# Raw weight buffers in the column-pair phase: released after the low-part matmuls and counted on one semaphore for every quad

A Trainium2 kernel in raw Bass, reviewed for correctness before it was run.

## The reference

~~~python
import math
import jax, jax.numpy as jnp
from jax import lax
import numpy as np
D_MODEL = 4096
BATCH = 1
SEQ = 256
DEPTH = 1
MLA_HEADS = 16
Q_LORA_RANK = 1024
KV_LORA_RANK = 512
QK_NOPE_DIM = 128
QK_ROPE_DIM = 64
QK_HEAD_DIM = QK_NOPE_DIM + QK_ROPE_DIM
V_HEAD_DIM = 128
MLA_WIDTH = MLA_HEADS * V_HEAD_DIM
ROPE_THETA = 10000.0
Q_BLOCK = 128
DIL_GROUPS = ((128, 1), (512, 4), (2048, 16))
N_DIL_GROUPS = 3
DSWA_HEADS_PER_GROUP = 8
DSWA_HEADS = N_DIL_GROUPS * DSWA_HEADS_PER_GROUP
DSWA_HEAD_DIM = 128
DSWA_QKV_WIDTH = DSWA_HEADS * DSWA_HEAD_DIM
DSWA_WIDTH = DSWA_HEADS_PER_GROUP * DSWA_HEAD_DIM
REL_BUCKETS = 32
REL_MAX_DISTANCE = 1024
DEEPNORM_ALPHA = (2.0 * DEPTH) ** 0.25
DEEPNORM_BETA = (8.0 * DEPTH) ** -0.25
LN_EPS = 1e-5
RMS_EPS = 1e-6
NEG_INF = -1e30
IN_SPLITS = (
    Q_LORA_RANK,
    KV_LORA_RANK + QK_ROPE_DIM,
    DSWA_QKV_WIDTH,
    DSWA_QKV_WIDTH,
    DSWA_QKV_WIDTH,
    MLA_WIDTH,
    DSWA_WIDTH,
    D_MODEL,
    D_MODEL,
)
IN_WIDTH = sum(IN_SPLITS)
IN_OFFSETS = tuple(int(v) for v in np.cumsum(IN_SPLITS)[:-1])
DSWA_V_START = IN_OFFSETS[3]
DSWA_V_END = IN_OFFSETS[4]
kernel_name = "hybrid_mla_dilated_window_encoder_layer"
def layer_norm(x, g, b):
    xf = x.astype(jnp.float32)
    mu = jnp.mean(xf, axis=-1, keepdims=True)
    xc = xf - mu
    var = jnp.mean(xc * xc, axis=-1, keepdims=True)
    return (xc * lax.rsqrt(var + LN_EPS) * g.astype(jnp.float32) + b.astype(jnp.float32)).astype(x.dtype)
def rms_norm(x, g):
    xf = x.astype(jnp.float32)
    y = xf * lax.rsqrt(jnp.mean(xf * xf, axis=-1, keepdims=True) + RMS_EPS)
    return (y * g.astype(jnp.float32)).astype(x.dtype)
def rope(t, cos, sin):
    half = t.shape[-1] // 2
    t1 = t[..., :half].astype(jnp.float32)
    t2 = t[..., half:].astype(jnp.float32)
    return jnp.concatenate([t1 * cos - t2 * sin, t2 * cos + t1 * sin], axis=-1).astype(t.dtype)
def t5_bucket(rel):
    nb = REL_BUCKETS // 2
    max_exact = nb // 2
    n = jnp.abs(rel)
    nf = jnp.maximum(n, 1).astype(jnp.float32)
    large = max_exact + (jnp.log(nf / max_exact) / math.log(REL_MAX_DISTANCE / max_exact)
                         * (nb - max_exact)).astype(jnp.int32)
    large = jnp.minimum(large, nb - 1)
    return jnp.where(rel > 0, nb, 0) + jnp.where(n < max_exact, n, large)
def mla_attention(q_a, kv_a, q_a_norm_g, w_q_b, kv_a_norm_g, w_kv_b):
    B, S, _ = q_a.shape
    q = (rms_norm(q_a, q_a_norm_g) @ w_q_b).reshape(B, S, MLA_HEADS, QK_HEAD_DIM)
    q_nope, q_pe = q[..., :QK_NOPE_DIM], q[..., QK_NOPE_DIM:]
    c_kv, k_pe = kv_a[..., :KV_LORA_RANK], kv_a[..., KV_LORA_RANK:]
    kv = (rms_norm(c_kv, kv_a_norm_g) @ w_kv_b).reshape(B, S, MLA_HEADS, QK_NOPE_DIM + V_HEAD_DIM)
    k_nope, v = kv[..., :QK_NOPE_DIM], kv[..., QK_NOPE_DIM:]
    pos = jnp.arange(S, dtype=jnp.float32)
    inv_freq = 1.0 / (ROPE_THETA ** (jnp.arange(0, QK_ROPE_DIM, 2, dtype=jnp.float32) / QK_ROPE_DIM))
    ang = pos[:, None] * inv_freq[None, :]
    cos, sin = jnp.cos(ang), jnp.sin(ang)
    q_pe = rope(q_pe, cos[None, :, None, :], sin[None, :, None, :])
    k_pe = rope(k_pe, cos[None], sin[None])
    scale = QK_HEAD_DIM ** -0.5
    n_blk = S // Q_BLOCK
    def to_blocks(t):
        return jnp.moveaxis(t.reshape(B, n_blk, Q_BLOCK, t.shape[2], t.shape[3]), 1, 0)
    def attend(blk):
        qn_b, qp_b = blk
        s = (jnp.einsum('bqhd,bkhd->bhqk', qn_b, k_nope)
             + jnp.einsum('bqhd,bkd->bhqk', qp_b, k_pe)).astype(jnp.float32) * scale
        p = jax.nn.softmax(s, axis=-1)
        return jnp.einsum('bhqk,bkhd->bqhd', p.astype(v.dtype), v)
    o = lax.map(attend, (to_blocks(q_nope), to_blocks(q_pe)))
    return jnp.moveaxis(o, 0, 1).reshape(B, S, MLA_WIDTH)
def dilated_band_attention(q, k, v, bias_tab, window, dil):
    B, S, H, Dh = q.shape
    half = window // (2 * dil)
    L = -(-S // (half * dil)) * half
    nb = L // half
    Sp = L * dil
    pad = ((0, 0), (0, Sp - S), (0, 0), (0, 0))
    def to_res(t):
        return jnp.pad(t, pad).reshape(B, L, dil, H, Dh).transpose(0, 2, 1, 3, 4)
    def band(t):
        widths = [(0, 0), (0, 0), (half, half)] + [(0, 0)] * (t.ndim - 3)
        tb = jnp.pad(t, widths).reshape(t.shape[:2] + (nb + 2, half) + t.shape[3:])
        return jnp.concatenate([tb[:, :, :-2], tb[:, :, 1:-1], tb[:, :, 2:]], axis=3)
    qr = to_res(q).reshape(B, dil, nb, half, H, Dh)
    kb = band(to_res(k))
    vb = band(to_res(v))
    valid = (jnp.arange(Sp) < S).reshape(L, dil).T[None]
    kvalid = band(valid)
    steps = jnp.arange(3 * half)[None, :] - half - jnp.arange(half)[:, None]
    in_band = jnp.abs(steps) <= half
    bias = jnp.transpose(bias_tab[t5_bucket(steps * dil)], (2, 0, 1)).astype(jnp.float32)
    s = jnp.einsum('brnqhd,brnkhd->brnhqk', qr, kb).astype(jnp.float32) * (Dh ** -0.5) + bias
    mask = in_band & kvalid[:, :, :, None, None, :]
    s = jnp.where(mask, s, NEG_INF)
    m = jnp.max(s, axis=-1, keepdims=True)
    p = jnp.exp(s - m)
    den = jnp.sum(p, axis=-1, keepdims=True)
    o = jnp.einsum('brnhqk,brnkhd->brnqhd', (p / den).astype(v.dtype), vb)
    lse = (m + jnp.log(den))[..., 0]
    o = o.reshape(B, dil, L, H, Dh).transpose(0, 2, 1, 3, 4).reshape(B, Sp, H, Dh)[:, :S]
    lse = lse.transpose(0, 1, 2, 4, 3).reshape(B, dil, L, H).transpose(0, 2, 1, 3).reshape(B, Sp, H)[:, :S]
    return o, lse
def dilated_mixture(dq, dk, dv, rel_bias):
    B, S, _ = dq.shape
    q = dq.reshape(B, S, DSWA_HEADS, DSWA_HEAD_DIM)
    k = dk.reshape(B, S, DSWA_HEADS, DSWA_HEAD_DIM)
    v = dv.reshape(B, S, DSWA_HEADS, DSWA_HEAD_DIM)
    outs, lses = [], []
    for g, (window, dil) in enumerate(DIL_GROUPS):
        hs = slice(g * DSWA_HEADS_PER_GROUP, (g + 1) * DSWA_HEADS_PER_GROUP)
        o, lse = dilated_band_attention(q[:, :, hs], k[:, :, hs], v[:, :, hs], rel_bias[:, hs], window, dil)
        outs.append(o)
        lses.append(lse)
    w = jax.nn.softmax(jnp.stack(lses, axis=0), axis=0)
    mix = jnp.sum(w[..., None] * jnp.stack(outs, axis=0).astype(jnp.float32), axis=0)
    return mix.astype(dq.dtype).reshape(B, S, DSWA_WIDTH)
def setup_inputs(seed: int = 0) -> dict:
    key = jax.random.key(seed)
    ks = jax.random.split(key, 16)
    f32 = jnp.float32
    x = jax.random.normal(ks[0], (BATCH, SEQ, D_MODEL), f32)
    emb_ln_g = 1.0 + 0.02 * jax.random.normal(ks[1], (D_MODEL,), f32)
    emb_ln_b = 0.02 * jax.random.normal(ks[2], (D_MODEL,), f32)
    rel_bias = 0.5 * jax.random.normal(ks[3], (REL_BUCKETS, DSWA_HEADS), f32)
    col_scale = jnp.ones((IN_WIDTH,), f32).at[DSWA_V_START:DSWA_V_END].set(DEEPNORM_BETA)
    w_in = jax.random.normal(ks[4], (DEPTH, D_MODEL, IN_WIDTH), f32) * (D_MODEL ** -0.5) * col_scale
    q_a_norm_g = 1.0 + 0.02 * jax.random.normal(ks[5], (DEPTH, Q_LORA_RANK), f32)
    w_q_b = jax.random.normal(ks[6], (DEPTH, Q_LORA_RANK, MLA_HEADS * QK_HEAD_DIM), f32) * (Q_LORA_RANK ** -0.5)
    kv_a_norm_g = 1.0 + 0.02 * jax.random.normal(ks[7], (DEPTH, KV_LORA_RANK), f32)
    kv_col_scale = jnp.tile(jnp.concatenate([jnp.ones((QK_NOPE_DIM,), f32),
                                             jnp.full((V_HEAD_DIM,), DEEPNORM_BETA, f32)]), MLA_HEADS)
    w_kv_b = (jax.random.normal(ks[8], (DEPTH, KV_LORA_RANK, MLA_HEADS * (QK_NOPE_DIM + V_HEAD_DIM)), f32)
              * (KV_LORA_RANK ** -0.5) * kv_col_scale)
    w_o_mla = jax.random.normal(ks[9], (DEPTH, MLA_WIDTH, D_MODEL), f32) * (MLA_WIDTH ** -0.5) * DEEPNORM_BETA
    w_o_dswa = jax.random.normal(ks[10], (DEPTH, DSWA_WIDTH, D_MODEL), f32) * (DSWA_WIDTH ** -0.5) * DEEPNORM_BETA
    w_out = jax.random.normal(ks[11], (DEPTH, D_MODEL, D_MODEL), f32) * (D_MODEL ** -0.5) * DEEPNORM_BETA
    ln_g = 1.0 + 0.02 * jax.random.normal(ks[12], (DEPTH, D_MODEL), f32)
    ln_b = 0.02 * jax.random.normal(ks[13], (DEPTH, D_MODEL), f32)
    return {"x": x, "emb_ln_g": emb_ln_g, "emb_ln_b": emb_ln_b, "rel_bias": rel_bias,
            "w_in": w_in, "q_a_norm_g": q_a_norm_g, "w_q_b": w_q_b, "kv_a_norm_g": kv_a_norm_g,
            "w_kv_b": w_kv_b, "w_o_mla": w_o_mla, "w_o_dswa": w_o_dswa, "w_out": w_out,
            "ln_g": ln_g, "ln_b": ln_b}
def reference(x, emb_ln_g, emb_ln_b, rel_bias, w_in, q_a_norm_g, w_q_b, kv_a_norm_g,
              w_kv_b, w_o_mla, w_o_dswa, w_out, ln_g, ln_b):
    h = layer_norm(x, emb_ln_g, emb_ln_b)
    for l in range(DEPTH):
        proj = h @ w_in[l]
        q_a, kv_a, dq, dk, dv, g_mla, g_dswa, r_mla, r_dswa = jnp.split(proj, IN_OFFSETS, axis=-1)
        a = mla_attention(q_a, kv_a, q_a_norm_g[l], w_q_b[l], kv_a_norm_g[l], w_kv_b[l])
        y_mla = (a * jax.nn.silu(g_mla)) @ w_o_mla[l]
        b = dilated_mixture(dq, dk, dv, rel_bias)
        y_dswa = (b * jax.nn.silu(g_dswa)) @ w_o_dswa[l]
        merged = jax.nn.sigmoid(r_mla) * y_mla + jax.nn.sigmoid(r_dswa) * y_dswa
        out = merged @ w_out[l]
        h = layer_norm(DEEPNORM_ALPHA * h + out, ln_g[l], ln_b[l])
    return h
_drawn_inputs = setup_inputs
def setup_inputs(seed=0):
    import zlib
    import numpy as np
    out = dict(_drawn_inputs(seed))
    spreads = {}
    factors = {'emb_ln_g': 2.775,
     'emb_ln_b': 2.823,
     'rel_bias': 8.0,
     'w_in': 4.713,
     'q_a_norm_g': 8.0,
     'w_q_b': 8.0,
     'kv_a_norm_g': 8.0,
     'w_kv_b': 7.679,
     'w_o_mla': 8.0,
     'w_o_dswa': 7.627,
     'w_out': 5.752,
     'ln_g': 2.875,
     'ln_b': 2.879}
    for name, (base, spread) in spreads.items():
        noise = np.random.default_rng([zlib.crc32(name.encode()), seed]).standard_normal(out[name].shape)
        drawn = base * np.exp(spread * noise) if base else spread * noise
        out[name] = __import__('jax').numpy.asarray(drawn.astype(out[name].dtype))
    for name, factor in factors.items():
        out[name] = (out[name] * factor).astype(out[name].dtype)
    return out
~~~

## The kernel before

This version passed the check below.

Parts that the change does not touch are left out, as marked.

~~~python
import numpy as np
from contextlib import ExitStack, contextmanager
import concourse.bass as bass
from concourse import mybir
F32 = mybir.dt.float32
F32R = mybir.dt.float32r
ALU = mybir.AluOpType
ACT = mybir.ActivationFunctionType
AX = mybir.AxisListType
P = 128
D = 4096
SEQ = 256
TT = SEQ // P
Q_RANK, KV_RANK = 1024, 512
MLA_HEADS, NOPE, ROPE, HD = 16, 128, 64, 128
QHD = NOPE + ROPE
MLA_W = MLA_HEADS * HD
GROUPS = ((128, 1), (512, 4), (2048, 16))
NG, GH = len(GROUPS), 8
DS_W = GH * HD
QKV_W = NG * DS_W
BUCKETS, MAX_DIST = 32, 1024
ALPHA = 2.0 ** 0.25
LN_EPS, RMS_EPS, NEG = 1e-5, 1e-6, -1e30
MLA_SCALE, DS_SCALE = QHD ** -0.5, HD ** -0.5
COL_QA = 0
COL_KVA = COL_QA + Q_RANK
COL_DQ = COL_KVA + KV_RANK + ROPE
COL_DK = COL_DQ + QKV_W
COL_DV = COL_DK + QKV_W
COL_GM = COL_DV + QKV_W
COL_GD = COL_GM + MLA_W
COL_RM = COL_GD + DS_W
COL_RD = COL_RM + D
RES, LEN = TT, P
NDR, NDL = 2 * RES - 1, 2 * LEN - 1
ROWLEN = NDR * NDL
PITCH = 768
CW = 512
RING = 4
XPARTS = D // CW
AHEAD = 3
Z_CUTS = (0, 2, 4, 8, 16, 24, 32)
WARM = 3
KT = D // P
QUAD = CW // HD
UNIT_Q = 2 * QHD
KV_PAIRS, OTHER_PAIRS, GATE_PAIRS = 6, 2, 7
PAIRS = KV_PAIRS + OTHER_PAIRS + GATE_PAIRS
QUADS = KT // 2
BLOCK_COLS = [COL_DK + CW * n for n in range(2 * KV_PAIRS)] + [COL_GM + CW, COL_GM + 2 * CW, COL_GM + 3 * CW, COL_RD + 7 * CW] \
    + [COL_RM + CW + CW * n for n in range(2 * GATE_PAIRS)]
K_BLOCK, V_BLOCK, GM_BLOCK = 0, KV_PAIRS, 2 * KV_PAIRS
RM_BLOCK = GM_BLOCK + 2 * OTHER_PAIRS
RD_BLOCKS = [RM_BLOCK + GATE_PAIRS + n for n in range(GATE_PAIRS)] + [GM_BLOCK + 3]
SEVEN = tuple(range(2, QUADS - 1, 2))
NQ = PAIRS * QUADS
RAWS, HIS = 4, 3
def is_seven(g):
    return g % QUADS in SEVEN
def hi_buffer(g):
    return 0 if g == 0 else (g + 1) % HIS
def sevens_before(g):
    return sum(is_seven(n) for n in range(g))
def splits_before(g):
    return g + sevens_before(g)
def pair_loads(p):
    return [(0, 2, BLOCK_COLS[2 * p])] if BLOCK_COLS[2 * p + 1] == BLOCK_COLS[2 * p] + CW else \
        [(i, 1, BLOCK_COLS[2 * p + i]) for i in range(2)]
def quad_arrivals(g):
    return 16 * sum(len(pair_loads(n // QUADS)) for n in range(g % RAWS, g + 1, RAWS))
def gated_pieces(p):
    if p < KV_PAIRS + OTHER_PAIRS - 1:
# ... lines 74 to 86 left out
def bucket_table():
# ... lines 88 to 95 left out
    table[b, np.arange(rel.size)] = 1.0
    for g, (window, dil) in enumerate(GROUPS):
        ok = (n % dil == 0) & (n <= window // 2)
        table[BUCKETS + g] = np.where(ok, 0.0, NEG)
# ... lines 100 to 155 left out
SECTIONS, NSLOTS, NCHUNKS = sections()
SEC = {s.name: s for s in SECTIONS}
# ... lines 158 to 166 left out
def slots_of(section):
    n = 0
    for ci, c in enumerate(section.chunks):
        for j in range(c.slots):
            yield c, ci, j, n
# ... lines 172 to 187 left out
VECTOR_STEPS = {"mla": 3, "dswa": 36, "out": 8}
POOL_STEPS = {"mla": 2}
T_STEPS = (("qa0", 6), ("qa0", 10), ("qa0", 14), ("kva0", 4), ("kva0", 8), ("kva0", 12), ("kva1", 12))
LAST_BLOCKS = D // CW
LAST_STORES = tuple((t, first, n) for t in range(TT) for first, n in ((0, 1), (1, 2), (3, 2), (5, 2), (7, 1)))
ROWS_LO = 32
ROWS = ROWS_LO + 3
def z_piece_of(k):
    return [n for n, end in enumerate(Z_CUTS[1:]) if k < end][0]
def bias_dmas(head):
    return TT if head < QUAD else 1
def bias_arrivals(head):
    return 16 * sum(bias_dmas(n) for n in range(head + 1) if n % 2 == head % 2)
def program(nc, x, emb_g, emb_b, rel_bias, w_in, qa_g, w_qb, kva_g, w_kvb, w_om, w_od, w_out, ln_g, ln_b, out):
# ... lines 202 to 205 left out
    blocks_d = nc.dram_tensor("pair_blocks", (2 * PAIRS, P, TT, CW), F32).ap()
    bias_rows_d = nc.dram_tensor("bias_rows", (NG * GH, PITCH), F32).ap()
    with ExitStack() as ctx:
        K = 1024
        base = (nc.sbuf_base + 31) // 32 * 32
        OPER = base
        RINGS = OPER + 64 * K
        R_A = RINGS + 48 * K
        R_B = R_A + 32 * K
        R_C = R_B + 16 * K
        SMALL = R_C + 32 * K
        def sb(name, at_, shape, dt=F32):
            return nc.alloc_sbuf_tensor_at(name, shape, dt, offset=at_).ap()
        oper_hi = sb("oper_hi", OPER, [P, KT, SEQ], F32R)
        oper_lo = sb("oper_lo", OPER + 32 * K, [P, KT, SEQ], F32R)
        w_raw = sb("w_raw", RINGS, [P, RING, 2 * CW])
        w_hi = sb("w_hi", RINGS + 16 * K, [P, RING, 2 * CW], F32R)
# ... lines 223 to 229 left out
        relb = sb("relb", R_B + 8 * K, [BUCKETS + NG, NG * GH])
        t_hi = sb("t_hi", R_A, [P, len(SEVEN), 4, P], F32R)
        t_lo = sb("t_lo", R_A + 14 * K, [P, len(SEVEN), 4, P], F32R)
        h_pair = sb("h_pair", R_A + 28 * K, [P, 2, SEQ])
        t_val = sb("t_val", R_A + 30 * K, [P, 4, P])
        q_raw = [sb(f"q_raw{n}", at_, [P, 4, CW]) for n, at_ in enumerate((R_B, R_B + 8 * K, RINGS + 32 * K, RINGS + 40 * K))]
        q_low = [sb(f"q_low{n}", at_, [P, 4, CW], F32R) for n, at_ in enumerate((R_B, R_B + 8 * K, RINGS + 32 * K, RINGS + 40 * K))]
        q_hi = [sb(f"q_hi{n}", at_, [P, 7, CW], F32R) for n, at_ in enumerate((R_C, RINGS, RINGS + 14 * K))]
        q_sum = [sb(f"q_sum{n}", R_C + 32 * K + 3328 + n * 6 * K, [P, 3, CW]) for n in range(2)]
        q_sum_low = [sb(f"q_sum_low{n}", R_C + 32 * K + 3328 + n * 6 * K, [P, 3, CW], F32R) for n in range(2)]
# ... lines 240 to 268 left out
        NV = 2 * KT + Q_RANK // P + KV_RANK // P
# ... lines 270 to 277 left out
        TAIL = o + 3328
# ... lines 279 to 306 left out
        acc = [ctx.enter_context(nc.psum_tensor(f"acc{n}", [P, TT, CW], F32)) for n in range(2)]
        BK = [ctx.enter_context(nc.psum_tensor(f"bank{n}", [P, CW], F32)) for n in range(4)]
        bA, bB, bC, bD = BK
        def sem(name):
            return ctx.enter_context(nc.semaphore(name))
# ... lines 312 to 334 left out
        (r_sig, merged, mT_ps, m_hi, m_lo, h_done, ln_zeroed, ln_raw_loaded, ln_hi, ln_lo,
         last_ps, last_taken, shift_ready, shift_ps, shift_rows_ready, offsets_ps, y_done, stored) = (
            sem(n) for n in ("r_sig", "merged", "mT_ps", "m_hi", "m_lo", "h_done",
                             "ln_zeroed", "ln_raw_loaded", "ln_hi", "ln_lo", "last_ps", "last_taken", "shift_ready", "shift_ps",
                             "shift_rows_ready", "offsets_ps", "y_done", "stored"))
        q_loaded = [sem(f"q_loaded{n}") for n in range(RAWS)]
        (t_step, t_made, t_hi_ready, t_lo_ready, sum_step, sums_ready, q_hi_ready, q_lo_ready, quad_done, p1_out, u_done, c_done,
         c_gated, blocks_stored, fourth_stored, raw_free, sig_m_loaded, sig_d_loaded) = (
            sem(n) for n in ("t_step", "t_made", "t_hi_ready", "t_lo_ready", "sum_step", "sums_ready", "q_hi_ready", "q_lo_ready",
                             "quad_done", "p1_out", "u_done", "c_done", "c_gated", "blocks_stored", "fourth_stored", "raw_free",
                             "sig_m_loaded", "sig_d_loaded"))
        emb_loaded, x_again, ln_g_loaded = ([sem(f"{name}{n}") for n in range(2)] for name in ("emb_loaded", "x_again", "ln_g_loaded"))
        x_rows = x[0].rearrange("(p t) d -> p t d", t=TT)
        out_rows = out[0].rearrange("(p t) d -> p t d", t=TT)
        weights = {"in": w_in[0], "qb": w_qb[0], "kvb": w_kvb[0], "om": w_om[0], "od": w_od[0], "out": w_out[0]}
        left = {"h": (oper_hi, oper_lo), "qa": (qa_hi, qa_lo), "kva": (kva_hi, kva_lo), "am": (am_hi, am_lo),
                "b": (b_hi, b_lo)}
        block = ctx.enter_context(nc.Block())
        def tok(t):
            return slice(t * P, (t + 1) * P)
        def offsets(t, n):
            return (acc[0][:, 0, :], acc[0][:, 1, :], bA[:, :], bB[:, :], bC[:, :], acc[1][:, 0, :], acc[1][:, 1, :])[(t * LAST_BLOCKS + n) % 7]
        def store(engine, t, first, n):
            cols = slice(first * CW, (first + n) * CW)
            engine.wait_ge(y_done, t * LAST_BLOCKS + first + n)
            engine.dma_start(out_rows[:, t, cols], resid[:, t, cols]).then_inc(stored, 16)
        side_banks = [b[:, :] for b in BK]
        acc_banks = [acc[n][:, t, :] for n in range(2) for t in range(TT)]
        def direct_banks(p):
            return side_banks if p % 2 == 0 else acc_banks
        def mixed_banks(p):
            return direct_banks(p + 1)
        def slot_index(section, i, n):
            return at(i, section.per_slot, section.slot0 + n)
        def chunk_index(section, i, ci):
            return at(i, section.per_chunk, section.chunk0 + ci)
        def wait_slot_done(engine, section, i, n):
            engine.wait_ge(slot_done, at(i, section.per_slot, section.slot0 + n + 1))
        def wait_before_rewrite(engine, semaphore, section, i, n):
            if i is not None or section.slot0 + n >= RING:
                engine.wait_ge(semaphore, at(i, section.per_slot, section.slot0 + n - RING + 1))
        def merge_block(i, c):
            return 0 if i is not None else {"yd6": 6, "yd_last": 7}[c.side]
        def merged_tiles(i, c, j):
            return bass.ds(i * 4 + 2 * (j - 2), 2) if i is not None else slice(4 * merge_block(i, c) + 2 * (j - 2), 4 * merge_block(i, c) + 2 * (j - 1))
        def chunk_ahead(si, n):
            s = SECTIONS[si]
            if n < s.per_slot:
                return [c for c, ci, j, m in slots_of(s) if m == n][0]
            if si + 1 == len(SECTIONS) or s.name == "start":
                return None
            c = SECTIONS[si + 1].chunks[0]
            assert s.turns is None or (c.kt, c.width) == (s.chunks[0].kt, s.chunks[0].width)
            return c
        @block.sync
        def _(sp):
            for n in range(XPARTS):
                cols = slice(n * D // XPARTS, (n + 1) * D // XPARTS)
                sp.dma_start(x_sb[:, :, cols], x_rows[:, :, cols]).then_inc(x_loaded[n], 16)
            sp.wait_ge(x_loaded[XPARTS - 4], 16)
            def quad_loads():
                for g in range(NQ):
                    p, q = g // QUADS, g % QUADS
                    if g == 0:
                        sp.wait_ge(rows_stored, 16)
                    elif g in (2, 3):
                        sp.wait_ge(slot_done, SEC["start"].per_slot - (2 if g == 2 else 0))
                    elif g >= RAWS and is_seven(g - RAWS):
                        sp.wait_ge(raw_free, sevens_before(g - RAWS) + 1)
                    elif g >= RAWS:
                        sp.wait_ge(quad_done, g - RAWS + 1)
                    for i, n, col in pair_loads(p):
                        rows = w_in[0][2 * q * P:(2 * q + 2) * P, col:col + n * CW]
                        sp.dma_start(q_raw[g % RAWS].rearrange("p (a i) n -> p a (i n)", a=2)[:, :, i * CW:(i + n) * CW],
                                     rows.rearrange("(a p) n -> p a n", p=P)).then_inc(q_loaded[g % RAWS], 16)
                sp.wait_ge(quad_done, NQ - 2)
            for s in SECTIONS:
                if s.name == "gates":
                    quad_loads()
                with turns(nc, sp, s) as i:
                    first = [c.col if i is None else sp.snap(i * c.per + c.col) for c in s.chunks]
                    bare = [m for c, _, j, m in slots_of(s) if i is not None and j == 0 and c.col == 0]
                    for c, ci, j, n in slots_of(s):
                        if n not in bare:
                            wait_before_rewrite(sp, w_lo_ready, s, i, n + 1 if n + 1 in bare else n)
                        if s.name == "gates" and n == 3:
                            sp.wait_ge(quad_done, NQ - 1)
                        rows = weights[c.w][j * c.kt * P:(j + 1) * c.kt * P]
                        cols = rows[:, bass.ds(first[ci], c.width)]
                        ring = w_raw[:, n % RING, 0:c.kt * c.width].rearrange("p (a n) -> p a n", a=c.kt)
                        sp.dma_start(ring, cols.rearrange("(a p) n -> p a n", p=P)).then_inc(w_loaded[n % RING], 16)
            for piece in LAST_STORES[0::2]:
                store(sp, *piece)
            sp.wait_ge(stored, 16 * len(LAST_STORES))
        @block.tensor
        def _(pe):
            def product(s, i, c, ci, j, n):
                if j == 0 and (i is not None or s.chunk0 + ci >= 2):
                    pe.wait_ge(acc_free, at(i, s.per_chunk, s.chunk0 + ci - 1))
                pe.wait_ge(w_lo_ready, at(i, s.per_slot, s.slot0 + n + 1))
                hi, lo = left[c.left]
                result = acc[(s.chunk0 + ci) % 2]
                for a in range(c.kt):
                    k = j * c.kt + a
                    first, last = k == 0, k == c.slots * c.kt - 1
                    wh = w_hi[:, n % RING, a * c.width:(a + 1) * c.width]
                    wl = w_lo[:, n % RING, a * c.width:(a + 1) * c.width]
                    for t in range(TT):
                        y = result[:, t, 0:c.width]
                        pe.matmul(y, hi[:, k, tok(t)], wh, start=first, stop=False)
                        pe.matmul(y, hi[:, k, tok(t)], wl, start=False, stop=False)
                        ins = pe.matmul(y, lo[:, k, tok(t)], wh, start=False, stop=last)
                ins.then_inc(slot_done, 1)
            def three(y, hi, lo, wh, wl, start, stop):
                pe.matmul(y, hi, wh, start=start, stop=False)
                pe.matmul(y, hi, wl, start=False, stop=False)
                return pe.matmul(y, lo, wh, start=False, stop=stop)
            def direct_quad(p, q):
                g = p * QUADS + q
                raw_lo, hi = q_low[g % RAWS], q_hi[hi_buffer(g)]
                banks = direct_banks(p)
                pe.wait_ge(q_lo_ready, splits_before(g + 1))
                for i in range(2):
                    for t in range(TT):
                        if q == 0 and p:
                            if i == 0 and t == 0:
                                pe.wait_ge(p1_out, p)
                            else:
                                pe.wait_ge(u_done, 4 * (p - 1) + (1 if i == 0 else 2 if t == 0 else 4))
                        for a in range(2):
                            k = 2 * q + a
                            ins = three(banks[2 * i + t], oper_hi[:, k, tok(t)], oper_lo[:, k, tok(t)], hi[:, 2 * a + i, :],
                                        raw_lo[:, 2 * a + i, :], q == 0 and a == 0, q == QUADS - 1 and a == 1)
                ins.then_inc(quad_done, 1)
            def seven_quad(p, q):
                g, n = p * QUADS + q, SEVEN.index(q)
                raw_lo, hi = q_low[g % RAWS], q_hi[hi_buffer(g)]
                sum_lo = q_sum_low[sevens_before(g) % 2]
                first, last = n == 0, n == len(SEVEN) - 1
                p2, p3, p4, x = direct_banks(p)
                p1, p6, p7, p5 = mixed_banks(p)
                if p == 0 and first:
                    pe.wait_ge(acc_free, 4)
                    pe.wait_ge(t_lo_ready, len(SEVEN))
                elif first:
                    pe.wait_ge(c_done, 4 * p)
                k1, k2 = 2 * q, 2 * q + 1
                pe.wait_ge(q_lo_ready, splits_before(g) + 1)
                three(p1, oper_hi[:, k1, tok(0)], oper_lo[:, k1, tok(0)], hi[:, 0, :], raw_lo[:, 0, :], first, last)
                three(p3, oper_hi[:, k2, tok(1)], oper_lo[:, k2, tok(1)], hi[:, 1, :], raw_lo[:, 1, :], False, False)
                three(p2, oper_hi[:, k2, tok(0)], oper_lo[:, k2, tok(0)], hi[:, 2, :], raw_lo[:, 2, :], False, False)
                three(p4, t_hi[:, n, 3, :], t_lo[:, n, 3, :], hi[:, 3, :], raw_lo[:, 3, :], False, False).then_inc(raw_free, 1)
                pe.wait_ge(q_lo_ready, splits_before(g) + 2)
                three(p5, t_hi[:, n, 0, :], t_lo[:, n, 0, :], hi[:, 4, :], sum_lo[:, 0, :], first, last)
                three(p7, t_hi[:, n, 1, :], t_lo[:, n, 1, :], hi[:, 5, :], sum_lo[:, 1, :], first, last)
                three(p6, t_hi[:, n, 2, :], t_lo[:, n, 2, :], hi[:, 6, :], sum_lo[:, 2, :], first, last).then_inc(quad_done, 1)
            def column_pairs():
                pe.wait_ge(nT_val, KV_RANK // P)
                pe.wait_ge(kpe_lo_ready, 1)
                for p in range(PAIRS):
                    for q in range(QUADS):
                        if q in SEVEN:
                            seven_quad(p, q)
                        else:
                            direct_quad(p, q)
                pe.wait_ge(p1_out, PAIRS)
                pe.wait_ge(u_done, 4 * PAIRS)
            def last_slots(s, j0):
                for t in range(TT):
                    for j in range(j0, KT // 2):
                        if t == 0:
                            pe.wait_ge(w_lo_ready, s.slot0 + j + 1)
                        for a in range(2):
                            k, y = 2 * j + a, acc[1][:, t, :]
                            wh = w_hi[:, j % RING, a * CW:(a + 1) * CW]
                            wl = w_lo[:, j % RING, a * CW:(a + 1) * CW]
                            pe.matmul(y, oper_hi[:, k, tok(t)], wh, start=False, stop=False)
                            pe.matmul(y, oper_hi[:, k, tok(t)], wl, start=False, stop=False)
                            ins = pe.matmul(y, oper_lo[:, k, tok(t)], wh, start=False, stop=k == KT - 1)
                    ins.then_inc(last_ps, 1)
            def hT_pair(b):
                pe.wait_ge(z_ready, TT * (z_piece_of(2 * b + 1) + 1))
                if b >= 4:
                    pe.wait_ge(hT_val, 2 * (b - 4) + 2)
                for a in range(2):
                    k = 2 * b + a
                    for t in range(TT):
                        ins = pe.transpose(BK[b % 4][:, a * SEQ + t * P:a * SEQ + (t + 1) * P],
                                           x_sb[:, t, k * P:(k + 1) * P], ident)
                ins.then_inc(hT_ps, 1)
            def first_product(j, c):
                if j == 0:
                    hT_pair(0)
                    hT_pair(1)
                pe.wait_ge(hT_hi, 2 * j + 2)
                pe.wait_ge(w_lo_ready, j + 1)
                wh, wl = ([w[:, j % RING, a * CW:(a + 1) * CW] for a in range(2)] for w in (w_hi, w_lo))
                for a in range(2):
                    for t in range(TT):
                        y, k = acc[0][:, t, :], 2 * j + a
                        pe.matmul(y, oper_hi[:, k, tok(t)], wh[a], start=k == 0, stop=False)
                        pe.matmul(y, oper_hi[:, k, tok(t)], wl[a], start=False, stop=False)
                if j + 2 < KT // 2:
                    hT_pair(j + 2)
                pe.wait_ge(hT_lo, 2 * j + 2)
                for a in range(2):
                    for t in range(TT):
                        y, k = acc[0][:, t, :], 2 * j + a
                        ins = pe.matmul(y, oper_lo[:, k, tok(t)], wh[a], start=False, stop=k == KT - 1)
                ins.then_inc(slot_done, 1)
            def bias_rows():
# ... lines 546 to 561 left out
            def mla_side(step, unit1, head1, chunks):
# ... lines 563 to 577 left out
                elif step == 3:
                    pe.wait_ge(qk_lo_ready, unit1)
                    for hh, bank in ((0, bD), (1, bA)):
                        for t in range(TT):
                            y = bank[:, t * SEQ:(t + 1) * SEQ]
                            pe.matmul(y, qn_hi[:, hh, tok(t)], kn_hi[:, hh, :], start=True, stop=False)
                            pe.matmul(y, qn_hi[:, hh, tok(t)], kn_lo[:, hh, :], start=False, stop=False)
                            pe.matmul(y, qn_lo[:, hh, tok(t)], kn_hi[:, hh, :], start=False, stop=False)
                            pe.matmul(y, qp_hi[:, hh, tok(t)], kpeT[:, :], start=False, stop=False)
                            ins = pe.matmul(y, qp_lo[:, hh, tok(t)], kpeT[:, :], start=False, stop=True)
                        ins.then_inc(scores, 1)
                elif step == 5:
# ... lines 590 to 596 left out
                elif step == 6:
                    for hh, ready in ((0, probsT0), (1, probsT1)):
                        pe.wait_ge(ready, unit1)
                        for t in range(TT):
                            for kt in range(TT):
                                ins = pe.matmul(bD[:, (2 * hh + t) * HD:(2 * hh + t + 1) * HD], probsT[:, hh, kt, tok(t)],
                                                v_sb[:, kt, hh, :], start=kt == 0, stop=kt == TT - 1)
                    ins.then_inc(o_ps, 1)
# ... lines 605 to 610 left out
            def heads_T(g, i, free):
                pe.wait_ge(acc_free, free)
                pe.wait_ge(dk_loaded, at(i, 16 * NG, 16 * (g + 1)))
                for n, (src, bank) in enumerate(((dk_sb, bA), (dk_sb, bB), (a_sb, bC), (a_sb, bD))):
                    for hh in range(2):
                        for t in range(TT):
# ... lines 617 to 620 left out
            def att(g, i, j, free):
# ... lines 622 to 625 left out
                for h in range(QUAD):
                    if j == 3 * h + 3:
# ... lines 628 to 631 left out
                        for t in range(TT):
                            keys = dkT[:, h, :] if g == 0 else dkT[:, h, tok(t)]
                            ins = pe.matmul(bank[:, t * kw:(t + 1) * kw], dqT[:, h, tok(t)], keys, start=True, stop=True)
                        ins.then_inc(dscores, 1)
                    if j == 3 * h + 5:
# ... lines 637 to 653 left out
            def side(s, i, c, ci, j):
                if c.side == "qa0" and j == 2:
                    bias_rows()
                elif c.side == "kva1":
# ... lines 658 to 663 left out
                    if j == 8:
                        pe.wait_ge(kpe_roped, 1)
                        for t in range(TT):
                            ins = pe.transpose(bC[0:ROPE, tok(t)], kva_sb[:, t, KV_RANK:KV_RANK + ROPE], ident)
                        ins.then_inc(kpe_ps, 1)
                elif c.side == "qa1":
# ... lines 670 to 728 left out
            def shift_to_rows(t):
                pe.wait_ge(shift_ready, t + 1)
                pe.transpose(bD[0:ROWS, tok(t)], shift_cols[:, t, 0:ROWS], ident).then_inc(shift_ps, 1)
            def offset_block(t, n):
                e = t * LAST_BLOCKS + n
# ... lines 734 to 738 left out
                elif e >= 7:
                    pe.wait_ge(y_done, e - 6)
                pe.matmul(offsets(t, n), shift_rows[:, tok(t)], ln_rows_sb[:, n * CW:(n + 1) * CW],
                          start=True, stop=True).then_inc(offsets_ps, 1)
            shift_to_rows(0)
# ... lines 744 to 750 left out
        def _(act):
# ... lines 752 to 778 left out
            def t_high(n):
                act.wait_ge(t_made, n + 1)
                act.activation(t_hi[:, n, :, :], t_val[:, :, :], ACT.Copy).then_inc(t_hi_ready, 1)
            def quad_high(g):
                r, h = g % RAWS, hi_buffer(g)
                if g >= HIS:
                    act.wait_ge(quad_done, g - HIS + 1)
                elif g == 1:
                    act.wait_ge(w_lo_ready, SEC["start"].per_slot)
                    act.wait_ge(slot_done, SEC["start"].per_slot - 1)
                elif g == 2:
                    act.wait_ge(quad_done, 1)
                if is_seven(g):
                    act.wait_ge(sums_ready, sevens_before(g) + 1)
                else:
                    act.wait_ge(q_loaded[r], quad_arrivals(g))
                act.activation(q_hi[h][:, 0:4, :], q_raw[r][:, :, :], ACT.Copy).then_inc(q_hi_ready, 1)
                if is_seven(g):
                    act.activation(q_hi[h][:, 4:7, :], q_sum[sevens_before(g) % 2][:, :, :], ACT.Copy).then_inc(q_hi_ready, 1)
            def first_product_out(p):
                act.wait_ge(quad_done, p * QUADS + QUADS - 1)
                if p:
                    act.wait_ge(fourth_stored, 16 * p)
# ... lines 802 to 808 left out
            def column_pairs():
                for g in range(NQ):
                    p, q = g // QUADS, g % QUADS
                    if p and q == 1:
                        first_product_out(p - 1)
# ... lines 814 to 816 left out
                first_product_out(PAIRS - 1)
                act.wait_ge(quad_done, NQ - 1)
                for n in range(AHEAD):
                    split_hi(SEC["gates"], None, SEC["gates"].chunks[0], n)
# ... lines 821 to 854 left out
            def att(g, i, j):
                kw = SEQ if g == 0 else P
                if j == 2:
                    for n, (dst, bank) in enumerate(((dkT, bA), (dqT, bC))):
                        act.wait_ge(dT_ps, at(i, 4 * NG, 4 * g + 2 * n + 1))
                        act.activation(dst[:, 0:2, :], bank[:, :].rearrange("p (a b) -> p a b", a=2), ACT.Copy).then_inc(dTA_ready, 1)
# ... lines 861 to 873 left out
            def side(s, i, c, ci, j, n):
# ... lines 875 to 930 left out
                elif c.side in ("yd", "yd6", "yd_last") and j in (2, 3):
                    act.wait_ge(mT_ps, at(i, 2, 2 * merge_block(i, c) + j - 1))
                    act.activation(oper_hi[:, merged_tiles(i, c, j), :], BK[j - 2][:, :].rearrange("p (a b) -> p a b", a=2),
                                   ACT.Copy).then_inc(m_hi, 1)
                elif c.side == "fin6" and j in (6, 8, 10, 12):
# ... lines 936 to 952 left out
            act.dma_start(bucket_sb[:, :], bucket_c).then_inc(bias_in, 16)
            for si, s in enumerate(SECTIONS):
                if s.name == "gates":
                    column_pairs()
# ... lines 957 to 963 left out
            for t in range(TT):
                act.wait_ge(var_ready, 4 + t)
                act.activation(stat[:, 2 + t:3 + t], stat[:, t:t + 1], ACT.Sqrt).then_inc(sqrt_ready, 1)
                act.wait_ge(shift_ps, t + 1)
                act.activation(shift_rows[:, tok(t)], bD[0:ROWS, tok(t)], ACT.Copy).then_inc(shift_rows_ready, 1)
            for piece in LAST_STORES[1::2]:
                store(act, *piece)
        @block.vector
        def _(dve):
# ... lines 973 to 998 left out
            def hT_pair(b):
                k, v = 2 * b, h_val[:, 2 * b % 4:2 * b % 4 + 2, :]
                dve.wait_ge(hT_val, k + 2)
                dve.tensor_copy(oper_hi[:, k:k + 2, :], v).then_inc(hT_hi, 2)
                dve.wait_ge(hT_hi, k + 2)
                dve.tensor_tensor(oper_lo[:, k:k + 2, :], v, oper_hi[:, k:k + 2, :].bitcast(F32), ALU.subtract).then_inc(hT_lo, 2)
            def evacuate(s, i, n, pieces):
                wait_slot_done(dve, s, i, n - 1)
# ... lines 1007 to 1009 left out
            def t_values(n):
                k = 2 * SEVEN[n]
                count = 4 * n
                if n == 0:
                    dve.wait_ge(hT_lo, KT)
                dve.tensor_tensor(h_pair[:, :, :], oper_hi[:, k:k + 2, :].bitcast(F32), oper_lo[:, k:k + 2, :].bitcast(F32),
                                  ALU.add).then_inc(t_step, 1)
                b11, b12, b21, b22 = (h_pair[:, a, tok(t)] for a in range(2) for t in range(TT))
                t1, t3, t2, t4 = (t_val[:, m, :] for m in range(4))
                dve.wait_ge(t_step, count + 1)
# ... lines 1020 to 1024 left out
                dve.tensor_tensor(t4, b21, t2, ALU.subtract).then_inc(t_made, 1)
                dve.sem_inc(t_step, 1)
            def t_low(n):
                dve.wait_ge(t_hi_ready, n + 1)
                dve.tensor_tensor(t_lo[:, n, :, :], t_val[:, :, :], t_hi[:, n, :, :].bitcast(F32), ALU.subtract).then_inc(t_lo_ready, 1)
            def quad_sums(g):
                r, m = g % RAWS, sevens_before(g)
                raw, out_ = q_raw[r], q_sum[m % 2]
                dve.wait_ge(q_loaded[r], quad_arrivals(g))
                if m >= 2:
                    before = [n for n in range(g) if is_seven(n)][-2]
                    dve.wait_ge(quad_done, before + 1)
                a21 = raw[:, 1:2, :].broadcast_to([P, 2, CW])
                dve.tensor_tensor(out_[:, 0:2, :], a21, raw[:, 3::-3, :], ALU.add).then_inc(sum_step, 1)
# ... lines 1039 to 1042 left out
            def quad_low(g):
                r, h = g % RAWS, hi_buffer(g)
                dve.wait_ge(q_hi_ready, splits_before(g) + 1)
                dve.tensor_tensor(q_low[r], q_raw[r], q_hi[h][:, 0:4, :].bitcast(F32), ALU.subtract).then_inc(q_lo_ready, 1)
                if is_seven(g):
                    m = sevens_before(g) % 2
                    dve.wait_ge(q_hi_ready, splits_before(g) + 2)
                    dve.tensor_tensor(q_sum_low[m], q_sum[m], q_hi[h][:, 4:7, :].bitcast(F32), ALU.subtract).then_inc(q_lo_ready, 1)
            def mixed_out(p):
                p1, p6, p7, p5 = mixed_banks(p)
                c0, c1, c2, c3 = c_sb
                dve.wait_ge(p1_out, p + 1)
# ... lines 1055 to 1060 left out
            def direct_out(p):
                p2, p3, p4, x = direct_banks(p)
                c0, c1, c2, c3 = c_sb
                dve.wait_ge(quad_done, (p + 1) * QUADS)
                dve.wait_ge(u_done, 4 * (p + 1))
                dve.tensor_tensor(c3, x, c3, ALU.subtract).then_inc(c_done, 1)
                dve.tensor_tensor(c2, p4, c2, ALU.subtract).then_inc(c_done, 1)
                dve.tensor_tensor(c0, p2, c0, ALU.add).then_inc(c_done, 1)
                dve.tensor_tensor(c1, p3, c1, ALU.add).then_inc(c_done, 1)
            def column_pairs():
                for g in range(NQ):
# ... lines 1072 to 1090 left out
            def scale_latent(src, width, event, part):
# ... lines 1092 to 1096 left out
                else:
                    for t in range(TT):
                        ins = dve.tensor_scalar(src[:, t, 0:width], src[:, t, 0:width], stat[:, 6 + t:7 + t], None, ALU.mult)
                    ins.then_inc(normed, 1)
            def norm_split(hi, lo, b, event):
                for a in range(2):
                    k, v = 2 * b + a, n_val[:, (2 * event + a) % 4, :]
                    dve.wait_ge(nT_val, 2 * event + a + 1)
                    dve.tensor_copy(hi[:, k, :], v).then_inc(nT_hi, 1)
                    dve.wait_ge(nT_hi, 2 * event + a + 1)
                    dve.tensor_tensor(lo[:, k, :], v, hi[:, k, :].bitcast(F32), ALU.subtract).then_inc(nT_lo, 1)
            def silu(dst, src, sigmoids):
                dve.wait_ge(gate_sig, sigmoids)
# ... lines 1110 to 1191 left out
            def side(s, i, c, ci, j, n):
# ... lines 1193 to 1270 left out
                elif c.side in ("yd", "yd6", "yd_last"):
# ... lines 1272 to 1277 left out
                    if j in (2, 3):
                        k = merged_tiles(i, c, j)
                        dve.wait_ge(m_hi, at(i, 2, 2 * merge_block(i, c) + j - 1))
                        dve.tensor_tensor(oper_lo[:, k, :], BK[j - 2][:, :].rearrange("p (a b) -> p a b", a=2),
                                          oper_hi[:, k, :].bitcast(F32), ALU.subtract).then_inc(m_lo, 1)
                    if c.side == "yd_last" and j in (8, 10):
                        rows_again(None, 0, (j - 8) // 2)
# ... lines 1285 to 1426 left out
            def last_root(t):
# ... lines 1428 to 1445 left out
                steps.wait()
                dve.tensor_tensor(lo, shift, hi, ALU.subtract).then_inc(shift_ready, 1)
                cols = slice(last * CW, D)
                dve.wait_ge(ln_g_loaded[last % 2], 16 * (last // 2 + 1))
                steps.done(dve.tensor_tensor(resid[:, t, cols], resid[:, t, cols], ln_g_row[:, cols], ALU.mult))
            def finish(t, n):
# ... lines 1452 to 1466 left out
        def _(pool):
# ... lines 1468 to 1510 left out
            pool.wait_ge(blocks_stored, 32 * PAIRS)
            pool.wait_ge(quad_done, NQ)
            for k in range(3):
                pool.dma_start(gm_sb[:, :, (k + 1) * CW:(k + 2) * CW], blocks_d[GM_BLOCK + k]).then_inc(gm_loaded, 16)
# ... lines 1515 to 1557 left out
            for n in range(D // CW):
                cols = slice(n * CW, (n + 1) * CW)
                pool.wait_ge(slot_done, first + (KT // 2) * n)
                if n >= 2:
                    pool.wait_ge(h_done, n - 1)
                pool.dma_start(resid[:, :, cols], x_rows[:, :, cols]).then_inc(x_again[n % 2], 16)
                for row, vec in enumerate((emb_g, emb_b)):
                    pool.dma_start(emb_rows[n % 2][:, row, :], vec[cols].rearrange("(a n) -> a n", a=1).broadcast_to([P, CW])
                                   ).then_inc(emb_loaded[n % 2], 16)
                pool.wait_ge(slot_done, first + (KT // 2) * n + 3)
                pool.dma_start(ln_g_row[:, cols], ln_g[0:1, cols].broadcast_to([P, CW])).then_inc(ln_g_loaded[n % 2], 16)
                if n == 2:
# ... lines 1570 to 1573 left out
def kernel(x, emb_ln_g, emb_ln_b, rel_bias, w_in, q_a_norm_g, w_q_b, kv_a_norm_g, w_kv_b, w_o_mla, w_o_dswa, w_out,
# ... lines 1575 to 1582 left out
    for name, value in given.items():
        a = np.ascontiguousarray(value)
        arrays[f"in_{name}"] = a
        args.append(nc.dram_tensor(f"in_{name}", a.shape, mybir.dt.from_np(a.dtype), kind="ExternalInput").ap())
    out = nc.dram_tensor("out_h", (1, SEQ, D), F32, kind="ExternalOutput").ap()
# ... lines 1588 to 1590 left out
~~~

## The change

The column-pair phase streams weight quads through four raw buffers whose contents are replaced in place by their low parts. The change issues every matmul that reads the low part first, signals `raw_free` there, and only then runs the matmuls on the high part. The next load into that buffer can then start earlier than the end of the quad. Sync now waits on one running count, `raw_free >= g - RAWS + 1`, for all quads. The quads that open a pair keep their old matmul order and add their unit to the count at the end.

~~~diff
--- before.py
+++ after.py
@@ -398,12 +398,10 @@
                     if g == 0:
                         sp.wait_ge(rows_stored, 16)
                     elif g in (2, 3):
                         sp.wait_ge(slot_done, SEC["start"].per_slot - (2 if g == 2 else 0))
-                    elif g >= RAWS and is_seven(g - RAWS):
-                        sp.wait_ge(raw_free, sevens_before(g - RAWS) + 1)
                     elif g >= RAWS:
-                        sp.wait_ge(quad_done, g - RAWS + 1)
+                        sp.wait_ge(raw_free, g - RAWS + 1)
                     for i, n, col in pair_loads(p):
                         rows = w_in[0][2 * q * P:(2 * q + 2) * P, col:col + n * CW]
                         sp.dma_start(q_raw[g % RAWS].rearrange("p (a i) n -> p a (i n)", a=2)[:, :, i * CW:(i + n) * CW],
                                      rows.rearrange("(a p) n -> p a n", p=P)).then_inc(q_loaded[g % RAWS], 16)
@@ -453,8 +451,19 @@
                 g = p * QUADS + q
                 raw_lo, hi = q_low[g % RAWS], q_hi[hi_buffer(g)]
                 banks = direct_banks(p)
                 pe.wait_ge(q_lo_ready, splits_before(g + 1))
+                if q:
+                    parts = [(i, t, a) for i in range(2) for t in range(TT) for a in range(2)]
+                    for i, t, a in parts:
+                        ins = pe.matmul(banks[2 * i + t], oper_hi[:, 2 * q + a, tok(t)], raw_lo[:, 2 * a + i, :], start=False, stop=False)
+                    ins.then_inc(raw_free, 1)
+                    for i, t, a in parts:
+                        y, k = banks[2 * i + t], 2 * q + a
+                        pe.matmul(y, oper_hi[:, k, tok(t)], hi[:, 2 * a + i, :], start=False, stop=False)
+                        ins = pe.matmul(y, oper_lo[:, k, tok(t)], hi[:, 2 * a + i, :], start=False, stop=q == QUADS - 1 and a == 1)
+                    ins.then_inc(quad_done, 1)
+                    return
                 for i in range(2):
                     for t in range(TT):
                         if q == 0 and p:
                             if i == 0 and t == 0:
@@ -463,10 +472,11 @@
                                 pe.wait_ge(u_done, 4 * (p - 1) + (1 if i == 0 else 2 if t == 0 else 4))
                         for a in range(2):
                             k = 2 * q + a
                             ins = three(banks[2 * i + t], oper_hi[:, k, tok(t)], oper_lo[:, k, tok(t)], hi[:, 2 * a + i, :],
-                                        raw_lo[:, 2 * a + i, :], q == 0 and a == 0, q == QUADS - 1 and a == 1)
+                                        raw_lo[:, 2 * a + i, :], a == 0, False)
                 ins.then_inc(quad_done, 1)
+                pe.sem_inc(raw_free, 1)
             def seven_quad(p, q):
                 g, n = p * QUADS + q, SEVEN.index(q)
                 raw_lo, hi = q_low[g % RAWS], q_hi[hi_buffer(g)]
                 sum_lo = q_sum_low[sevens_before(g) % 2]
@@ -479,12 +489,16 @@
                 elif first:
                     pe.wait_ge(c_done, 4 * p)
                 k1, k2 = 2 * q, 2 * q + 1
                 pe.wait_ge(q_lo_ready, splits_before(g) + 1)
-                three(p1, oper_hi[:, k1, tok(0)], oper_lo[:, k1, tok(0)], hi[:, 0, :], raw_lo[:, 0, :], first, last)
-                three(p3, oper_hi[:, k2, tok(1)], oper_lo[:, k2, tok(1)], hi[:, 1, :], raw_lo[:, 1, :], False, False)
-                three(p2, oper_hi[:, k2, tok(0)], oper_lo[:, k2, tok(0)], hi[:, 2, :], raw_lo[:, 2, :], False, False)
-                three(p4, t_hi[:, n, 3, :], t_lo[:, n, 3, :], hi[:, 3, :], raw_lo[:, 3, :], False, False).then_inc(raw_free, 1)
+                four = ((p1, oper_hi[:, k1, tok(0)], oper_lo[:, k1, tok(0)]), (p3, oper_hi[:, k2, tok(1)], oper_lo[:, k2, tok(1)]),
+                        (p2, oper_hi[:, k2, tok(0)], oper_lo[:, k2, tok(0)]), (p4, t_hi[:, n, 3, :], t_lo[:, n, 3, :]))
+                for m, (y, b_hi_, b_lo_) in enumerate(four):
+                    ins = pe.matmul(y, b_hi_, raw_lo[:, m, :], start=m == 0 and first, stop=False)
+                ins.then_inc(raw_free, 1)
+                for m, (y, b_hi_, b_lo_) in enumerate(four):
+                    pe.matmul(y, b_hi_, hi[:, m, :], start=False, stop=False)
+                    pe.matmul(y, b_lo_, hi[:, m, :], start=False, stop=m == 0 and last)
                 pe.wait_ge(q_lo_ready, splits_before(g) + 2)
                 three(p5, t_hi[:, n, 0, :], t_lo[:, n, 0, :], hi[:, 4, :], sum_lo[:, 0, :], first, last)
                 three(p7, t_hi[:, n, 1, :], t_lo[:, n, 1, :], hi[:, 5, :], sum_lo[:, 1, :], first, last)
                 three(p6, t_hi[:, n, 2, :], t_lo[:, n, 2, :], hi[:, 6, :], sum_lo[:, 2, :], first, last).then_inc(quad_done, 1)
~~~

## The check

The check is the build for the chip, then a run in the instruction-level simulator with its race detector on. The run must end, and the outputs must be finite and agree with the reference within bounds. The ways it can end:

A. it passes
B. a data race: two accesses to the same memory (SBUF, PSUM or DRAM) that nothing orders, a PSUM bank conflict among them
C. a semaphore race: a wait that different increments can meet, or an increment or clear that is not ordered with a wait and can change what the wait sees
D. deadlock or hang: instructions wait on each other for ever, whether the build finds the cycle, the simulator stops, or the run times out
E. NaN or inf turns up in an output or on the way
F. wrong values: finite, but they differ from the reference by more than the check allows
G. a read of memory that was never written or still holds another tile's data, or an access out of bounds
H. the build refuses the kernel: no space, an operand or instruction that the hardware rules do not allow, or a check of the builder such as low-precision accumulation
I. the chip stops the program with an error

## The review, before the run

**Counts.** Sync loads quad g >= 4 after `sp.wait_ge(raw_free, g - RAWS + 1)`. Each quad must therefore add exactly one, in order.
- Direct quads with q > 0 add one at the eighth low matmul.
- Seven quads add one at the fourth low matmul.
- Quads with q == 0 add one through `pe.sem_inc(raw_free, 1)`.

The total is 15 * 16 = 240, and the last wait (g = 239) needs 236. No wait lacks an increment. The new early signals add no PE wait, so no new cycle appears.

**Raw buffers, q > 0 and seven quads.** The writer of each load is the sync DMA. The readers are ACT `quad_high` and DVE `quad_sums` and `quad_low`; DVE then writes `q_low` in place and PE reads it. PE waits on `q_lo_ready`, which DVE raises after `q_hi_ready`, so the ACT and DVE accesses are covered. The increment sits on the last matmul that reads `raw_lo`, and matmuls complete in order. This is safe. The remaining matmuls read only `hi`, `oper_*`, `t_*` and `sum_lo`.

**Raw buffers, q == 0.** This is the place that deserves the least trust. The last matmul carries `ins.then_inc(quad_done, 1)`, and the release follows as the separate instruction `pe.sem_inc(raw_free, 1)`. The Trainium skill's PSUM page says a sequencer-only semaphore operation waits only for earlier instructions to be dispatched, and that it is not a completion signal.

The 24 matmuls of a q == 0 quad fit in TensorE's 64-deep queue. For g = 0, `sem_inc` can make `raw_free` 1 while matmuls still read `q_low[0]`. Sync then passes `wait_ge(raw_free, 1)` for g = 4 and its DMA overwrites `q_raw[0]`, the same bytes. The old code waited there on `quad_done >= 1`, which is attached to the last matmul. No other edge remains: ACT and DVE finish with the buffer earlier, and `q_loaded[0]` says nothing about PE. The same holds at g = 16, 32 and so on.

The existing `dve.sem_inc(t_step, 1)` is no precedent for publishing completion. `t_made`, attached to the instruction, carries that dependency to ACT.

A second effect follows at pair boundaries. The `raw_free` unit of g = 15 is attached to a matmul, while that of g = 16 comes from the sequencer. The waits before the second one (`q_lo_ready`, `p1_out`, `u_done`) do not require quad 15 to be done. The value 16 could be reached by the wrong increment. The g = 4 overwrite comes first.

If the detector takes `sem_inc` as ordered behind earlier matmuls of its engine, both concerns vanish. The code's own DVE waits, such as `dve.wait_ge(hT_hi, k + 2)` after its own copy, suggest that issue and completion are kept apart.

**High buffers.** `quad_high` still waits `quad_done, g - HIS + 1`, and `quad_done` remains on the last matmul of each quad. The hand-over to the gates section still uses `quad_done` at NQ - 2 and NQ - 1. Safe.

**PSUM flags.** Direct banks start at q == 0 with `a == 0`. The later reordered matmuls all have `start=False`. `p1` starts on its low matmul at q == 2 and stops on its last matmul at q == 14. Direct banks stop at q == 15 with a == 1. The interleaved groups lie in separate banks, so no start clears another group's bits. Safe.

**Indices.** `raw_lo[:, 2 * a + i, :]` and `hi[:, 2 * a + i, :]` match the old call. The tuple `four` keeps the old order p1, p3, p2, p4 with parts 0 to 3. Safe.

**Numerics.** The same three products are summed in another order. The difference is rounding only.

**Semaphores on loads.** `q_loaded[r]` for g + 4 cannot rise before PE passes `q_lo_ready` for g, so the earlier waits on it have been met, even with an early `sem_inc`.

Chances: A 0.35, B 0.54, C 0.05, D 0.01, E 0.01, F 0.02, G 0.01, H 0.01, I 0.00.

Forecast: B

## The result

The version failed with a data race.

~~~text
RaceCondition: Single-core race (core 0)
WRITE(q_raw0_65) without proper synchronization with prior op READ(q_low0_69) which is PE instruction #856, but this WRITE is only synchronized with PE instructions through #848. The current op is SDMA packets on HWDGE queue of SP (qSPDynamicHW) engines 0,1,2,3,4,5,6,7,8,9,10,11,12,13,14,15 (#76 on engine 0).
Prior Instruction I-2955 :  PE Matmult out=[dt.float32@bank1_set:[[512, 128], [1, 512]]] in=[dt.float32r@q_low0_69_set:[[2048, 128], [1, 512]], dt.float32r@oper_hi_49_set+128:[[8192, 128], [1, 128]]] start_tensor_calc=False stop_tensor_calc=False tile_size=(128, 128) tile_position=(0, 0) 
Current Instruction I-289 :  SP DMACopy wait:S[raw_free]>=1 out=[dt.float32@q_raw0_65_set:[[2048, 128], [1024, 2], [1, 1024]]] in=[dt.float32@in_w_in_set+22614592:[[22080, 128], [2826240, 2], [1, 1024]]] queue=qSPDynamicHW mode=Copy oob_is_err=True cce_op=AluOpType.bypass single_packet=False ant_dge_precooked=True  update:S[q_loaded0]+=16
~~~

## The repair

A later version passed the same check. Against the failing version:

~~~diff
--- before.py
+++ after.py
@@ -393,20 +393,22 @@
                 sp.dma_start(x_sb[:, :, cols], x_rows[:, :, cols]).then_inc(x_loaded[n], 16)
             sp.wait_ge(x_loaded[XPARTS - 4], 16)
             def quad_loads():
                 for g in range(NQ):
                     p, q = g // QUADS, g % QUADS
                     if g == 0:
                         sp.wait_ge(rows_stored, 16)
                     elif g in (2, 3):
                         sp.wait_ge(slot_done, SEC["start"].per_slot - (2 if g == 2 else 0))
+                    elif g >= RAWS and (g - RAWS) % QUADS == 0:
+                        sp.wait_ge(quad_done, g - RAWS + 1)
                     elif g >= RAWS:
-                        sp.wait_ge(raw_free, g - RAWS + 1)
+                        sp.wait_ge(raw_free, g - RAWS - (g - RAWS) // QUADS)
                     for i, n, col in pair_loads(p):
                         rows = w_in[0][2 * q * P:(2 * q + 2) * P, col:col + n * CW]
                         sp.dma_start(q_raw[g % RAWS].rearrange("p (a i) n -> p a (i n)", a=2)[:, :, i * CW:(i + n) * CW],
                                      rows.rearrange("(a p) n -> p a n", p=P)).then_inc(q_loaded[g % RAWS], 16)
                 sp.wait_ge(quad_done, NQ - 2)
             for s in SECTIONS:
                 if s.name == "gates":
                     quad_loads()
                 with turns(nc, sp, s) as i:
@@ -469,19 +471,18 @@
                             if i == 0 and t == 0:
                                 pe.wait_ge(p1_out, p)
                             else:
                                 pe.wait_ge(u_done, 4 * (p - 1) + (1 if i == 0 else 2 if t == 0 else 4))
                         for a in range(2):
                             k = 2 * q + a
                             ins = three(banks[2 * i + t], oper_hi[:, k, tok(t)], oper_lo[:, k, tok(t)], hi[:, 2 * a + i, :],
                                         raw_lo[:, 2 * a + i, :], a == 0, False)
                 ins.then_inc(quad_done, 1)
-                pe.sem_inc(raw_free, 1)
             def seven_quad(p, q):
                 g, n = p * QUADS + q, SEVEN.index(q)
                 raw_lo, hi = q_low[g % RAWS], q_hi[hi_buffer(g)]
                 sum_lo = q_sum_low[sevens_before(g) % 2]
                 first, last = n == 0, n == len(SEVEN) - 1
                 p2, p3, p4, x = direct_banks(p)
                 p1, p6, p7, p5 = mixed_banks(p)
                 if p == 0 and first:
                     pe.wait_ge(acc_free, 4)
~~~

## Which parts matter

Each of these was run through the same check:

- only the part of the repair at lines 402 to 403 (from `elif g >= RAWS:`) of the failing version: failed with a data race, as before
- only the part of the repair at lines 478 to 478 (from `pe.sem_inc(raw_free, 1)`) of the failing version: deadlocked ("DeadlockException: Deadlock detected! / simulate(): machine quiescent with 42 timeline(s) still parked — deadlock: /   core 0 I-12894: parked on SemWait { wait: SyncWait { sync_type: semaphore, id: 213, ant_name: Some("sums_ready"), wait_mode: sem_ge_imm, wait_value: Some(15), wait_reg: None }, receive_overhead_ns: 8 }")

## Why

**The fault.** In a quad with q == 0, `direct_quad` ends with `ins.then_inc(quad_done, 1)` and then `pe.sem_inc(raw_free, 1)`. The first increment belongs to the last matmul and fires when that matmul completes. The second is a separate instruction and is tied to no matmul. Sync now trusts it: `sp.wait_ge(raw_free, g - RAWS + 1)` guards the next load into the same buffer.

**The message, counted out.**
- The write is `SP DMACopy wait:S[raw_free]>=1` into `q_raw0`. The value `g - RAWS + 1` is 1 at g = 4, and 4 % RAWS is 0. The source offset agrees: 22614592 is 1024 * 22080 + 4672, which is row 8 * P and column COL_DK, so p = 0 and q = 4.
- The read takes the first 512 columns of `q_low0` with `oper_hi` at +128 and writes `bank1`. That is part 0, k = 0, tok(1), `banks[1]`, hence g = 0, i = 0, t = 1, a = 0. It is the second product in `three`, `hi` by `wl`, and the eighth matmul of quad 0.
- The write is ordered with PE only through #848, and the read is #856. If each matmul takes one number, #848 lies just before quad 0's first matmul. The `sem_inc` then orders none of quad 0's reads. The numbering rule is not shown.

`q_raw[0]` and `q_low[0]` share their bytes. The load for g = 4 may therefore overwrite low parts that quad 0 has yet to read. The earlier version waited here on `quad_done`, which the last matmul carries.

**The repair.** For buffers last used by a q == 0 quad, sync waits on `quad_done, g - RAWS + 1`. The `sem_inc` is removed. With m = g - RAWS, the other loads wait for m - m // QUADS, which is the number of quads up to m that have q > 0. Each of those quads adds its unit on its last matmul that reads `raw_lo`. This restores a real completion edge, so it is a cure and not a silencing of the check.

The runs of parts show that the two parts belong together.
- **Only the new waits.** The `sem_inc` stays, so every `raw_free` threshold is met too early. At g = 5 the wait is for 1, and quad 0's `sem_inc` alone supplies it, so quad 1's reads of `q_low[1]` are unordered with the load. The run gave a data race. Its message is not printed, so which pair it named is not settled.
- **Only the removal.** Each pair gives 15 units, while the waits still expect 16. In sync's order, load 34 waits for 31. In PE's order, quads 0 to 32 give 33 - 3 = 30, and the next unit comes from quad 33's low matmuls. The tool shows a wait for `sums_ready` at 15. The only printed wait on that semaphore is in `quad_high`, and 15 is the seven at g = 34.
- The ring closes there if DVE runs `quad_sums(34)` before `quad_low(33)`, because quad 33 waits on `q_lo_ready`. DVE's loop is left out, so this link is inferred. Without such a lead, printed lines alone would stop the kernel at load 49: it needs 46, and quads 0 to 48 give 45.

**Not involved.** The reordering of low-part matmuls first, in `direct_quad` and `seven_quad`, stays in the passing version, as do its start and stop flags. Whether the detector would also have objected to `raw_free` taking increments from two unordered sources at pair boundaries was not reached. The full repair removes that as well.

## On a chip

Likely harmful: the PSUM page of the Trainium skill says a sequencer instruction's increment can fire once earlier instructions are dispatched, so the load could replace low parts that quad 0's matmuls still have to read, and the products would be wrong. This assumes that `pe.sem_inc` becomes such a sequencer instruction; no run on a chip is shown.

## The review in hindsight

The review was right in letter, place and trip. The deciding step was to separate two increments that stand next to each other: "the release follows as the separate instruction `pe.sem_inc(raw_free, 1)`". It then looked for any other edge from PE to the DMA, found none, and named g = 4 on `q_raw[0]`, which is the pair in the tool's message.

It also dismissed the apparent precedent `dve.sem_inc(t_step, 1)` for a sound reason: `t_made` on the instruction carries that dependency. Its total of 240 increments with a largest wait of 236 holds, so it rightly kept a missing count out of the forecast.

The condition "If the detector takes `sem_inc` as ordered behind earlier matmuls" was a fair doubt, since nothing shown before the run settled it; the run did. Its pair-boundary concern is neither confirmed nor refuted by the runs.

## What to carry to other kernels

When a change moves a buffer's release to another semaphore, check that every increment of that semaphore sits on the last instruction that reads the buffer, or on one that cannot complete before it. A separate `sem_inc` after that instruction, with no wait for its completion and no drain in between, does not say that it has completed, even when the line above it increments another semaphore correctly. If some trips stop giving a unit, recompute every threshold: here, removing the increment without changing the waits deadlocked, and changing the waits without removing the increment still raced.
